# A change to a kernel

A Trainium2 kernel in Tile. Each change is traced through the code before it is run; then its result is given, and at the end why.

## The inputs

From the reference program:

~~~python
D_MODEL = 1024
BATCH = 1
SEQ = 256
DEPTH = 4
N_MIXERS = 3
HEAD_DIM = 64
ROT_DIM = HEAD_DIM // 4
ROPE_THETA = 500000.0
NORM_EPS = 1e-6
D_FF = 4 * D_MODEL
DIFF_HEADS = D_MODEL // (2 * HEAD_DIM)
DIFF_QK_WIDTH = DIFF_HEADS * 2 * HEAD_DIM
DIFF_V_DIM = 2 * HEAD_DIM
DIFF_IN = 2 * DIFF_QK_WIDTH + DIFF_HEADS * DIFF_V_DIM
DENSE_Q_BLOCK = 128
MOBA_HEADS = D_MODEL // HEAD_DIM
MOBA_BLOCK = 256
MOBA_TOPK = 3
MOBA_Q_CHUNK = 32
MOBA_IN = 3 * MOBA_HEADS * HEAD_DIM
SWA_HEADS = D_MODEL // HEAD_DIM
SWA_KV_HEADS = SWA_HEADS // 8
SWA_WINDOW = 128
SWA_Q_BLOCK = SWA_WINDOW
SWA_IN = (SWA_HEADS + 2 * SWA_KV_HEADS) * HEAD_DIM
N_DIFF = (DEPTH + 2) // 3
N_MOBA = (DEPTH + 1) // 3
N_SWA = DEPTH // 3
kernel_name = "hybrid_diff_moba_swa_sink_trunk"
_drawn_inputs = setup_inputs
def setup_inputs(seed: int = 0) -> dict:
    key = jax.random.key(seed)
    ks = jax.random.split(key, 24)
    f32 = jnp.float32
    nrm = lambda k, shape, scale: jax.random.normal(k, shape, f32) * scale
    x = jax.random.normal(ks[0], (BATCH, SEQ, D_MODEL), f32)
    positions = jnp.broadcast_to(jnp.arange(SEQ, dtype=jnp.int32)[None, :], (BATCH, SEQ))
    return {
        "x": x,
        "positions": positions,
        "attn_norm_g": 1.0 + nrm(ks[1], (DEPTH, D_MODEL), 0.02),
        "mlp_norm_g": 1.0 + nrm(ks[2], (DEPTH, D_MODEL), 0.02),
        "diff_w_in": nrm(ks[3], (N_DIFF, D_MODEL, DIFF_IN), D_MODEL ** -0.5),
        "diff_w_out": nrm(ks[4], (N_DIFF, DIFF_HEADS * DIFF_V_DIM, D_MODEL), (DIFF_HEADS * DIFF_V_DIM) ** -0.5),
        "diff_lam_q1": nrm(ks[5], (N_DIFF, HEAD_DIM), 0.1),
        "diff_lam_k1": nrm(ks[6], (N_DIFF, HEAD_DIM), 0.1),
        "diff_lam_q2": nrm(ks[7], (N_DIFF, HEAD_DIM), 0.1),
        "diff_lam_k2": nrm(ks[8], (N_DIFF, HEAD_DIM), 0.1),
        "diff_subln_g": 1.0 + nrm(ks[9], (N_DIFF, DIFF_V_DIM), 0.02),
        "moba_w_in": nrm(ks[10], (N_MOBA, D_MODEL, MOBA_IN), D_MODEL ** -0.5),
        "moba_w_out": nrm(ks[11], (N_MOBA, MOBA_HEADS * HEAD_DIM, D_MODEL), (MOBA_HEADS * HEAD_DIM) ** -0.5),
        "swa_w_in": nrm(ks[12], (N_SWA, D_MODEL, SWA_IN), D_MODEL ** -0.5),
        "swa_b_in": nrm(ks[13], (N_SWA, SWA_IN), 0.02),
        "swa_sinks": nrm(ks[14], (N_SWA, SWA_HEADS), 0.5),
        "swa_w_out": nrm(ks[15], (N_SWA, SWA_HEADS * HEAD_DIM, D_MODEL), (SWA_HEADS * HEAD_DIM) ** -0.5),
        "mlp_w_up": nrm(ks[16], (DEPTH, D_MODEL, D_FF), D_MODEL ** -0.5),
        "mlp_w_down": nrm(ks[17], (DEPTH, D_FF, D_MODEL), 0.5 * D_FF ** -0.5),
        "final_norm_g": 1.0 + nrm(ks[18], (D_MODEL,), 0.02),
    }
def setup_inputs(seed=0):
    import zlib
    import numpy as np
    out = dict(_drawn_inputs(seed))
    spreads = {}
    factors = {'mlp_norm_g': 3.19,
     'diff_subln_g': 3.591,
     'swa_b_in': 24.706,
     'swa_sinks': 20.581,
     'final_norm_g': 8.299}
    for name, (base, spread) in spreads.items():
        noise = np.random.default_rng([zlib.crc32(name.encode()), seed]).standard_normal(out[name].shape)
        drawn = base * np.exp(spread * noise) if base else spread * noise
        out[name] = __import__('jax').numpy.asarray(drawn.astype(out[name].dtype))
    for name, factor in factors.items():
        out[name] = (out[name] * factor).astype(out[name].dtype)
    return out
~~~

## The kernel

This version passes the check below. Parts that the changes do not touch are left out, as marked.

~~~python
import math
from contextlib import ExitStack
import numpy as np
import concourse.bass as bass
import concourse.tile as tile
from concourse import bass_isa, mybir
from concourse._compat import with_exitstack
from concourse.masks import make_identity
F32 = mybir.dt.float32
F32R = mybir.dt.float32r
I32 = mybir.dt.int32
AF = mybir.ActivationFunctionType
OP = mybir.AluOpType
AX = mybir.AxisListType
P = 128
D = 1024
S = 256
NT = S // P
DEPTH = 4
FF = 4096
HD = 64
# ... lines 22 to 25 left out
RAW = 4
SPLIT = 3
# ... lines 28 to 40 left out
def f(ap):
    return ap.bitcast(F32)
class Task:
    def __init__(self, engine, cost, do, after, lag, rank, take, order, name):
        self.lag, self.rank, self.order, self.name, self.ways = lag, rank, order, name, {engine: (cost, do)}
        self.after, self.take, self.gives, self.done = [x for x in after if x is not None], take or {}, [], 0.0
def after(x, engine):
    return x.lag if x.engine != engine else OWN if engine in ("DVE", "ACT") else 0.0
class Plan:
    def __init__(self, room):
        self.tasks, self.room, self.now, self.named = [], room, None, 0
    def add(self, engine, cost, do, after=(), lag=None, rank=1, take=None, named=True):
        lag = {"PE": 0.2, "POOL": 0.08}.get(engine, 0.13) if lag is None else lag
        t = Task(engine, cost, do, after, lag, rank, take, len(self.tasks), self.named if named else None)
        self.tasks.append(t)
        self.named += named
        return t
    def give(self, name, tasks, holder, i=0):
        back = [name, holder, i, len(tasks)]
        for t in tasks:
            t.gives.append(back)
    def forth(self, key):
        tokens = {k: [(0.0, x) for x in ids] for k, ids in self.room.items()}
        waits, ready, free, given = [len(t.after) for t in self.tasks], {}, {}, {}
        self.progress = 0.0
        def open_(t):
            t.from_ = {e: max([0.0] + [x.end + after(x, e) for x in t.after]) for e in t.ways}
            t.main = next(iter(t.ways))
            for engine in t.ways:
                ready.setdefault(engine, []).append(t)
# ... lines 71 to 117 left out
    def back(self, last):
        waits, ready, free, held = [len(t.before) for t in self.tasks], {}, {}, [0.0] * len(self.tasks)
# ... lines 120 to 151 left out
        last, found = self.forth(self.first_key), []
# ... lines 153 to 159 left out
        for self.now in sorted(self.tasks, key=lambda t: t.start):
            self.now.ways[self.now.engine][1]()
class Ordered:
    def __init__(self, tc, engine):
        self.tc, self.engine = tc, engine
# ... lines 165 to 170 left out
def trunk(ctx: ExitStack, tc: tile.TileContext, xT, gains, lams, swa_row, fng, weights, out):
    nc = tc.nc
    V, A, G, T = (Ordered(tc, x) for x in (nc.vector, nc.scalar, nc.gpsimd, nc.tensor))
    cst = ctx.enter_context(tc.tile_pool(name="cst", bufs=1))
    tiny = ctx.enter_context(tc.tile_pool(name="tiny", bufs=2))
    sb = ctx.enter_context(tc.tile_pool(name="sb", bufs=2))
    ps = ctx.enter_context(tc.tile_pool(name="ps", bufs=4, space=bass.MemoryType.PSUM))
    def bank(name, i=0):
        j = plan.now.got["wk"][i] if plan.now else 0
        return ps.tile([P, 512], F32, tag=f"wk{j}", name=name, bufs=1)
    def two_banks(name):
        return ps.tile([P, 2, 512], F32, tag="acc", name=name, bufs=2)
    def room(j, shape, name, dt=F32):
        return sb.tile(shape, dt, tag=f"slot{j}", name=name, bufs=1)
    def r3(n):
        return lambda t: t.rearrange("p (a b) -> p a b", a=n)
    plan = Plan({"wk": range(4), "acc": range(2), "raw": range(RAW), "w": range(SPLIT), "e": (4, 5),
                 "et": (6, 7, 12, 13), "q": (2, 3), "o": range(2), "ns": range(2), "sq": range(2)})
    add, give = plan.add, plan.give
    def act(n, do, after=(), more=0.0, **kw):
        return add("ACT", 0.105 + 0.00083 * n + more, do, after, **kw)
    def dve(n, do, after=(), more=0.0, **kw):
        return add("DVE", 0.072 + 0.00104 * n + more, do, after, **kw)
    PSUM, SCALED, SUMMED = -0.04, 0.09, 0.19
    def either(costs, to_act, to_dve, after=(), **kw):
# ... lines 196 to 199 left out
        A.activation(o, x, AF.Copy, scale=scale)
    def on_dve(o, x, scale):
        V.tensor_scalar(o, x, scale, None, op0=OP.mult)
    def pe(cost, do, after=(), rank=1, **kw):
        return add("PE", cost, do, after, rank=rank, **kw)
    main = [None, 0.0]
    def product(cost, do, after, take=None, named=True):
        main[0] = t = pe(cost, do, [*after, main[0]], 2, take=take, named=named)
        main[1] += cost
        t.done = main[1]
        return t
    def matmul(o, lhsT, rhs, start, stop):
        T.matmul(o, lhsT, rhs, start=start, stop=stop, skip_group_check=True)
    def transpose(o, x):
        T.transpose(o, x, ident)
    def mm3(o, lh, ll, rh, rl, start, stop):
        matmul(o, lh, rh, start, False)
# ... lines 217 to 245 stand in the diff
            s = slice(*self.cuts[h:h + 2])
            V.tensor_tensor(self.tiles["wlo"][:, s], self.tiles["raw"][:, s], f(self.tiles["whi"][:, s]), op=OP.subtract)
        def at(self, w, n, k):
            return r3(n)(self.tiles[("whi", "wlo")[w]])[:, k]
# ... lines 250 to 255 stand in the diff
        return pieces[-1]
    def release(x):
        give("w", [main[0]], x.hi[0])
    hT = [cst.tile([P, 512], F32, name=f"hT{j}") for j in range(4)]
    xv = xT.rearrange("(b p) t -> p b t", p=P)
    gn = cst.tile([P, 2 * DEPTH * 8 + 2 + NT], F32, name="gn")
    gv = gn[:, :2 * DEPTH * 8].rearrange("p (k l b) -> p k l b", k=2, l=DEPTH)
    sg = gn[:, 2 * DEPTH * 8:2 * DEPTH * 8 + 2]
    posi = gn[:, 2 * DEPTH * 8 + 2:].bitcast(I32)
    h_ready = [None] * 8
    def load_x(after):
        d = sum(x is not None for x in h_ready)
# ... lines 268 to 305 left out
    def rotary_tables():
        last = [add("GIVEN", 3.3, lambda: None, lag=0.0)]
        def tiny_op(do, more=0.05):
            last[:] = [dve(0, do, last, more, rank=4)]
        def small(do, more=0.0):
# ... lines 311 to 314 left out
        lo = cst.tile([P, NT, 8], F32, name="an_lo")
# ... lines 316 to 318 left out
        part = cst.tile([P, NT, 8], F32, name="turns_part")
        for turn, bits in ((2.0 ** 16 * math.pi, 10), (2.0 * math.pi, 9), (2.0 * math.pi, 20)):
            E, step = (G, small) if bits == 10 else (V, tiny_op)
            def less(x, c, E=E, step=step):
                if E is V:
                    step(lambda: V.scalar_tensor_tensor(x, q, -c, x, op0=OP.mult, op1=OP.add))
                else:
                    step(lambda: G.tensor_scalar(part, q, -c, None, op0=OP.mult))
                    step(lambda: G.tensor_tensor(x, x, part, op=OP.add))
# ... lines 328 to 344 left out
        tiny_op(lambda: V.scalar_tensor_tensor(ab, an, -1.0, an, op0=OP.mult, op1=OP.max))
        tiny_op(lambda: V.tensor_scalar(ab, ab, -1.0, math.pi / 2, op0=OP.mult, op1=OP.add))
        def sines():
            A.activation(sn, an, AF.Sin)
            A.activation(cc[:, :, 0:8], ab, AF.Sin)
        last[:] = [add("ACT", 1.6, sines, last, rank=4)]
        tiny_op(lambda: V.tensor_copy(cc[:, :, 8:16], cc[:, :, 0:8]))
        tiny_op(lambda: V.tensor_scalar(nsn, sn, -1.0, None, op0=OP.mult))
        return last[0]
    def lambdas(after):
        lam_init = [0.8 - 0.6 * math.exp(-0.3 * i) for i in (0, 3)]
        st = {}
        def load():
# ... lines 358 to 364 stand in the diff
        def last():
            V.tensor_tensor(nlam, st["ls"][:, 1], st["ls"][:, 0], op=OP.subtract)
            for s in range(2):
                V.tensor_scalar(nlam[:, s:s + 1], nlam[:, s:s + 1], -lam_init[s], None, op0=OP.add)
                V.tensor_scalar(sg[:, s:s + 1], sg[:, s:s + 1], 1.0 - lam_init[s], None, op0=OP.mult)
        a = add("DMA", 0.8, load, [after], lag=6.5)
        a = dve(512, first, [a], 0.2, rank=4)
        a = act(4, lambda: A.activation(st["ls"], st["ls"], AF.Exp), [a], 1.2, rank=4)
        return dve(0, last, [a], 0.4, rank=4)
    def rsqrt(y, x, n):
        t = tiny.tile([P, n], F32, tag="nw", name="nw", bufs=6)
        V.tensor_scalar(y.bitcast(I32), x.bitcast(I32), -0.5, 1597463007.0, op0=OP.mult, op1=OP.add)
# ... lines 377 to 381 left out
    class Normed:
        def __init__(self, gain):
            self.gain, self.both, self.acc = gain, [None] * 4, None
            self.x, self.r = (cst.tile([P, NT], F32, name=f"{x}{next(norms)}") for x in ("nx", "nr"))
            self.hi, self.lo, self.last = [None] * 8, [None] * 8, None
        def part(self, d, after, on_vector=False):
            j, b = d // 2, d % 2
            def high():
                if self.both[j] is None:
                    self.both[j] = sb.tile([P, 2, 2, S], F32R, tag=f"hg{j}", name=f"hg{j}", bufs=1)
                A.activation(self.both[j][:, b, 0], hT[j][:, S * b:S * b + S], AF.Copy, scale=self.gain[:, d:d + 1])
# ... lines 393 to 403 left out
        def sum(self, j, after, rank=1):
            st = {}
            def square():
                if j == 0:
                    self.acc = sb.tile([P, 512], F32, tag="acc2", name="acc2", bufs=1)
# ... lines 409 to 421 left out
        def row(self, rank=1):
            def do():
                self.s = sb.tile([P, S], F32, tag="rows", name="rows", bufs=1)
                G.partition_all_reduce(self.s, self.acc[:, :S], P, bass_isa.ReduceOp.add)
            held = add("DVE", 0.84, lambda: None, [self.last], lag=-0.84, rank=rank)
            return add("POOL", 1.95, do, [self.last, held], rank=rank)
        def column(self, rank=1):
            x = self.x
            def do():
                s = self.s.rearrange("p (t m) -> p t m", t=NT)
                V.tensor_tensor(s, s, ident[:, None, :].to_broadcast([P, NT, P]), op=OP.mult)
                V.tensor_reduce(x, s, axis=AX.X, op=OP.add)
                V.tensor_scalar(x, x, 1.0 / D, EPS, op0=OP.mult, op1=OP.add)
            return x, dve(512, do, [self.row(rank)], 0.48, rank=rank)
        def column_by_products(self):
            x = self.x
            st = {}
            def do():
                st["p"] = bank("p_sum")
                for t in range(NT):
                    matmul(st["p"][:, P * t:P * t + P], self.acc[:, P * t:P * t + P], ones, True, True)
            def done():
# ... lines 444 to 449 left out
        def factor(self, by_products):
# ... lines 451 to 454 left out
    PRODUCTS = ((0, 0), (1, 0), (0, 1))
    STEPS = (0.2267, 0.12)
    def proj(n, width):
        st, last = {}, []
# ... lines 459 to 465 left out
    def projected(n, w, st, ks, width=512, order=PRODUCTS):
        per, done = 2048 // width, []
        for at, (t, k, a, b) in enumerate((t, k, a, b) for k in ks for a, b in order for t in range(NT)):
            def do(t=t, k=k, a=a, b=b):
                if not st:
                    st["p"] = two_banks("p_in")
                matmul(st["p"][:, t, :width], n.both[k // 2][:, k % 2, a, P * t:P * t + P], w.at(b, per, k % per),
                       k + a + b == 0, k == 7 and (a, b) == order[-1])
# ... lines 474 to 476 left out
    def first_two(n):
        made, st, done, order = [], ({}, {}), ([], []), PRODUCTS[::2] + PRODUCTS[1:2]
        def load(y, h, parts, last):
            return add("DMA", 3.4 / parts, lambda: made[y].load(h, parts), last, lag=2.0, take={"raw": 1} if h == 0 else None)
        loads, last = [[] for _ in range(4)], []
# ... lines 482 to 487 left out
        for h in range(4):
            last = [load_x(last)]
            last = [load(2, h, 4, last)]
            loads[2] += last
        for h in range(2):
            last = [load(3, h, 2, last)]
            loads[3] += last
        for y in range(4):
            made.append(piece(parts=len(loads[y]), loads=loads[y], **{"cuts": (0, 512, 1024, 1536, 2048)} if y < 3 else {}))
        for k in range(4):
            for y in range(2):
                done[y].extend(projected(n, made[y], st[y], [k], order=order))
                if k == 3:
                    release(made[y])
        for y in range(2):
            done[y].extend(projected(n, made[2 + y], st[y], range(4, 8), order=order))
# ... lines 504 to 511 stand in the diff
        V.tensor_tensor(tb[:, :, :, 8:16], x[:, :, :, 0:8],
                        sn[:, :, None, :].to_broadcast([P, NT, nsub, 8]), op=OP.mult)
        V.tensor_tensor(x[:, :, :, 0:16], ta, tb, op=OP.add)
    def roped(x, nsub, after):
        return dve(96 * nsub, lambda: rope(x[0].rearrange("p t (s e) -> p t s e", e=HD), nsub), after, 0.34)
    COLS = (slice(1, 1 + P), slice(1 + P, 1 + 3 * P))
    def scores(q, k, both, mask, sinks, sums_of, after, begin=None):
        st = {}
        def products():
            st["p"] = [bank("p_s0"), bank("p_s1", 1)]
# ... lines 522 to 531 left out
        first = pe(0.85 if both else 1.07, products, after, take={"wk": 2, "e": 1})
# ... lines 533 to 561 left out
        st = {}
        def do():
            st["p"] = bank("p_t")
            for j in range(3):
                transpose(st["p"][:, P * j:P * j + P], e()[:, 1 + P * j:1 + P * j + P])
# ... lines 567 to 571 left out
    class Keys:
        def __init__(self, both, after):
# ... lines 574 to 587 left out
        st = {}
        def do():
            st["p"] = bank("p_qk")
            for b in range(n):
                for t in range(NT):
                    transpose(st["p"][:, S * b + P * t:S * b + P * t + P], src(b, t))
        a = pe(0.225 * n, do, after, take={"wk": 1})
        return (lambda: st["p"][:, :S * n].rearrange("p (b m) -> p b m", m=S)), a
    class Queries:
        def __init__(self, both, src, after):
            p, a = turn(src, 2, after)
            def high():
                j = plan.now.got["q"][0]
                self.high = sb.tile([P, 2, S], F32R, tag=f"u{j - 2}", name="qh", bufs=1)
                self.both = room(j, [P, 2, 2, S], "qhl", F32R)
                A.activation(self.high, p(), AF.Copy, scale=0.125)
# ... lines 604 to 619 left out
        def high():
            for h, s in enumerate(HALVES):
                A.activation(keys.tiles[0][s, :n, h, :], p()[s], AF.Copy)
# ... lines 623 to 629 left out
        hi = add("ACT", 0.36 + 0.0017 * S * n, high, [a])
        lo = dve(2 * S * n, low, [hi], 0.3)
# ... lines 632 to 634 left out
        def __init__(self, slot):
            self.slot, self.parts, self.l0, self.et, self.ready, self.turn = slot, [None] * 8, {}, {}, {}, {}
# ... lines 637 to 673 left out
                ss = st["ss"] = tiny.tile([P, 2 * NT], F32, tag="ss", name="ss")
# ... lines 675 to 681 left out
                V.scalar_tensor_tensor(st["ss"], st["ss"], 1.0 / P, el, op0=OP.mult, op1=OP.add)
# ... lines 683 to 694 left out
            def high():
                st["both"] = room(14 + g, [P, 2, 2, S], "oo", F32R)
                A.activation(st["both"][:, :, 0], r3(2)(st["q"]), AF.Copy, scale=gain)
            def low():
                V.scalar_tensor_tensor(st["both"][:, :, 1], r3(2)(st["q"]), gain, f(st["both"][:, :, 0]),
                                       op0=OP.mult, op1=OP.subtract)
# ... lines 701 to 716 left out
        def __init__(self, mask, sinks):
            self.parts, self.mask, self.sinks, self.et, self.ready, self.turn = [None] * 8, mask, sinks, {}, {}, {}
# ... lines 719 to 761 left out
            def high():
                st["both"] = room(14 + g, [P, 2, 2, S], "oo", F32R)
                A.activation(st["both"][:, :, 0], r3(2)(st["p"]), AF.Copy)
            def low():
                V.tensor_tensor(st["both"][:, :, 1], r3(2)(st["p"]), f(st["both"][:, :, 0]), op=OP.subtract)
# ... lines 767 to 784 left out
        for at, c in enumerate((0, 1, "v", 2, 3, "v")):
# ... lines 786 to 822 left out
    def windowed(n, r, keys):
        st = {}
        def load():
# ... lines 826 to 829 left out
        loaded = add("DMA", 2.0, load, [main[0]], lag=2.0)
        negated = dve(0, lambda: V.tensor_scalar(st["rest"][:, 272:288], st["rest"][:, 256:272], -1.0, None, op0=OP.mult),
                      [loaded])
        class Sinks:
            def __init__(self, b):
                self.b = b
# ... lines 836 to 839 left out
        for c, (width, other, pairs) in enumerate(((512, S, (0,)), (256, 0, (1,)), (512, 0, (2, 3)))):
            p, last, begin = proj(n, width)
            got, tile = [], [lambda: room(0, [P, NT, 512], "vkq"), lambda: sb.tile([P, NT, S], F32, tag="o", name="qn"),
# ... lines 843 to 870 left out
    def joined(o, p, after):
        st = {}
        def cross():
            st["c"] = r3(2)(sb.tile([P, 512], F32, tag="cross", name="cross"))
            A.activation(st["c"], p()[..., S:], AF.Copy)
        a = act(512, cross, after, PSUM, rank=-1)
        return dve(512, lambda: V.tensor_tensor(o(), p()[..., :S], st["c"], op=OP.add), [a], 0.1, rank=-1)
    def out_proj(parts, n):
        banks, adds, begins = {}, [], []
        for g in range(4):
# ... lines 881 to 884 left out
            for a, d in order:
                def do(a=a, d=d, w=w, g=g):
                    if d // 4 not in banks:
                        banks[d // 4] = two_banks(f"p_d{d // 4}")
                    c, x = slice(P * d, P * d + P), parts[2 * g + a][2]
                    mm3(banks[d // 4][:, d // 2 % 2, S * (d % 2):S * (d % 2) + S], w.at(0, 2, a)[:, c], w.at(1, 2, a)[:, c],
                        x(0), x(1), g + a + d % 2 == 0, g + a == 4)
                t = product(0.36, do, [*parts[2 * g + a][:2], w.ready(0, 2, a), w.ready(1, 2, a)],
                            {"acc": 1} if g + a == 0 and d % 4 == 0 else None)
                if g + a == 0 and d % 4 == 0:
                    begins.append(t)
                if g == 3 and a and d % 4 == 3:
                    for j in (d // 2 - 1, d // 2):
                        s = dve(512, lambda j=j: V.tensor_tensor(hT[j], banks[j // 2][:, j % 2], hT[j], op=OP.add), [t],
                                rank=3)
                        adds.append(s)
                        n.part(2 * j, [s])
                        n.part(2 * j + 1, [s])
# ... lines 903 to 910 stand in the diff
            turn = (0, 1) if g % 2 == 0 else (1, 0)
            order = [(b, part, k) for part in turn for b in range(2) for k in range(8)]
            if g == 0:
                order = [(b, part, 4 * q + k) for q in range(2) for part in turn for k in range(4) for b in range(2)]
            for at, (b, part, k) in enumerate(order):
                def do(b=b, part=part, k=k, w=w, st=st, turn=turn):
                    if not st:
# ... lines 918 to 930 stand in the diff
                V.scalar_tensor_tensor(st["u"], st["t"], 0.0, st["t"], op0=OP.max, op1=OP.mult)
            def high(st=st, g=g):
                st["both"] = room(g, [P, 2, 2, S], "uu", F32R)
# ... lines 934 to 944 stand in the diff
            st = {}
            def to():
                st["y"] = sb.tile([P, 512], F32, tag="y", name="y")
                return r3(2)(st["y"])
            def scaled():
                V.tensor_tensor(r3(2)(st["y"]), r3(2)(st["y"]), row[0][:, None, :].to_broadcast([P, 2, S]), op=OP.mult)
                V.tensor_tensor(hT[j], st["y"], hT[j], op=OP.add)
            a = joined(to, p, [last])
            s = dve(1024, scaled, [a, row[1]], 0.2)
            n.part(2 * j, [s])
            n.part(2 * j + 1, [s])
            n.sum(j, [s])
            give("acc", [a], begin)
        for d in range(8):
            if d % 2 == 0:
                st = {}
            for h in range(2):
                w = piece()
                for part, k in ((part, k) for part in ((0, 1), (1, 0))[h] for k in range(16)):
                    def do(d=d, h=h, k=k, part=part, w=w, st=st):
                        if not st:
                            st["p"] = two_banks("p_down")
                        block_step(st["p"][:, d % 2], w.at(part, 16, k), us[16 * h + k][1](), part,
                                   h + k + part == 0, h == 1 and part == 0 and k == 15)
                    at = d % 2 + h + k + part
                    t = product(STEPS[part], do, [us[16 * h + k][0], w.ready(part, 16, k)], {"acc": 1} if at == 0 else None)
                    begin = t if at == 0 else begin
# ... lines 972 to 974 left out
    def stream_by_tokens():
        res, squares, last = [], [], None
        ends = main[0]
        def turns(x):
            if x == 0:
                res.extend(room(16 + t, [P, D], f"res{t}") for t in range(NT))
            squares.append(sb.tile([P, 2, 512], F32, tag=f"hg{2 + x}", name="squares", bufs=1))
            for j in range(2):
                V.transpose(squares[x][:, j], hT[2 * x + j])
        def moved(x, a):
            of = squares[x][32 * a:32 * a + 32].rearrange("p j (b t q k) -> p t q (j b) k", b=2, t=NT, q=4)
            for t in range(NT):
                for q in range(4):
                    to = res[t][32 * q:32 * q + 32, 512 * x:512 * x + 512].rearrange("p (c a k) -> p a c k", c=4, a=4)
                    A.activation(to[:, a], of[:, t, q], AF.Copy)
        for x in range(2):
            z = dve(1024, lambda x=x: turns(x), [ends, last], 0.1, named=False)
# ... lines 992 to 998 stand in the diff
        x = cst.tile([P, NT], F32, name="fx")
        r = cst.tile([P, NT], F32, name="fr")
        last = []
        def load():
            last.extend(sb.tile([P, D], F32, tag=f"hg{t}", name=f"last{t}", bufs=1) for t in range(NT))
            st["grow"] = sb.tile([P, D], F32, tag="hg2", name="grow", bufs=1)
            nc.sync.dma_start(st["grow"], bcast(fng, D))
        loaded = add("DMA", 1.0, load, [factor[1], res[1]], lag=2.0)
        squares, gained, ends_of = {0: [], 1: []}, {0: [], 1: []}, {}
# ... lines 1008 to 1014 stand in the diff
                             accum_out=ss[:, t, part:part + 1])
            a = dve(hi - lo, scaled, [*after, res[1], loaded], 0.15)
            ends_of[t] = [a]
            if hi - lo > S or lo % 512 == 0:
                squares[t].append(act(hi - lo, square, [a], SUMMED))
            else:
                plan.named += 1
            gained[t].append(dve(hi - lo, lambda: V.tensor_tensor(
                last[t][:, lo:hi], res[0][t][:, lo:hi], st["grow"][:, lo:hi], op=OP.mult), [a]))
            return a
        def gathered(t, p, after):
            def do():
                y = res[0][t][:, 512:]
                V.scalar_tensor_tensor(y, p(), factor[0][:, t:t + 1], y, op0=OP.mult, op1=OP.add)
            return dve(512, do, [after, res[1]], 0.15, named=False)
        def send(t):
            o = slice(t, t + 1)
            rows = slice(P * t, P * t + P)
# ... lines 1033 to 1043 left out
            def left():
                A.activation(last[t][:, :384], last[t][:, :384], AF.Copy, scale=r[:, o])
                A.dma_start(out[rows, :384], last[t][:, :384])
            def right():
                V.tensor_scalar(last[t][:, 384:], last[t][:, 384:], r[:, o], None, op0=OP.mult)
                nc.sync.dma_start(out[rows, 384:], last[t][:, 384:])
            a = dve(0, mean, squares[t][:2], 0.05)
            if t:
                a = dve(256, rest, [a, *ends_of[t]], 0.15, named=False)
            a = add("POOL", 0.55, power, [a])
            if t:
                act(384, left, [a, *gained[t]], SCALED)
                dve(320, right, [a, *gained[t]], SCALED)
# ... lines 1057 to 1095 stand in the diff
    row = cst.tile([P, S], F32, name="row")
    n = Normed(gv[:, 0, 0, :])
    for i in range(DEPTH):
        parts = mixer_layer(i, n)
        if i == 0:
            plan.named = 617
        n = Normed(gv[:, 1, i, :])
        adds = out_proj(parts, n)
        held = {}
        def then(g):
# ... lines 1106 to 1108 left out
            if g == 2 and i + 1 < DEPTH:
                s = n.row()
                def do(n=n):
                    V.tensor_scalar(row, n.s, 1.0 / D, EPS, op0=OP.mult, op1=OP.add)
                    V.reciprocal(row, row)
                held["row"] = (row, dve(1700, do, [s], 0.15))
            elif g == 2:
                factor = cst.tile([P, NT], F32, name="factor")
                other = cst.tile([P, 1], F32, name="other")
                x, a = n.column()
                held["factor"] = (factor, dve(0, lambda: V.reciprocal(factor, x), [a]))
                add("POOL", 0.6, lambda: G.tensor_tensor(other, factor[:, :1], minus_half[:, :1], op=OP.pow),
# ... lines 1121 to 1133 stand in the diff
    q, k, v = by_pairs(a[..., :1024]), a[..., 1024:1152], a[..., 1152:]
    return np.concatenate([v, k, q[..., :256]], axis=-1), q[..., 256:512], q[..., 512:]
def weight_pieces(arr):
    out = []
    def rows(w):
        out.append(w.reshape(-1, P, w.shape[1]).transpose(1, 0, 2).reshape(P, 2048))
    for i in range(DEPTH):
# ... lines 1141 to 1148 left out
        else:
            q, k, v = (wi[:, 1024 * j:1024 * j + 1024] for j in range(3))
            qk = [np.concatenate([x[:, 256 * c:256 * c + 256] for x in (q, k)], axis=1) for c in range(4)]
# ... lines 1152 to 1154 left out
            for w, h in order:
                rows(w[512 * h:512 * h + 512])
        for g in range(4):
            rows(wo[256 * g:256 * g + 256])
        up, down = arr("mlp_w_up")[i], arr("mlp_w_down")[i]
        for g in range(16):
            rows(up[:, 256 * g:256 * g + 256])
        if i + 1 < DEPTH:
            for d in range(8):
# ... lines 1164 to 1172 stand in the diff
    from concourse.bass_utils import run_bass_kernel_spmd
    def arr(name):
        return np.asarray(inputs[name])
    def blocks(g):
        return np.ascontiguousarray(np.moveaxis(g.reshape(*g.shape[:-1], 8, P), -1, 0))
    given = {
        "xT": arr("x")[0].T,
        "gains": np.concatenate(
            [blocks(arr("attn_norm_g")).reshape(P, -1), blocks(arr("mlp_norm_g")).reshape(P, -1),
             arr("diff_subln_g").T, arr("positions")[0].reshape(NT, P).T.view(np.float32)], axis=1),
        "lams": np.stack([arr("diff_lam_" + x) for x in ("q1", "k1", "q2", "k2")]),
        "swa_row": np.concatenate(
# ... lines 1185 to 1190 left out
    for name, a in given.items():
        a = np.ascontiguousarray(a)
        arrays[f"in_{name}"] = a
        args.append(nc.dram_tensor(f"in_{name}", a.shape, mybir.dt.from_np(a.dtype), kind="ExternalInput").ap())
    args.append(nc.dram_tensor("out", (S, D), F32, kind="ExternalOutput").ap())
    with tile.TileContext(nc) as tc:
        trunk(tc, *args)
    res = run_bass_kernel_spmd(nc, [arrays], core_ids=[0])
    return np.asarray(res.results[0]["out"])[None]
~~~

## The check

Each version is built for the chip and then run in the instruction-level simulator with its race detector on. The run must end, and the outputs must be finite and agree with the reference within bounds. A version can fail by a data race, a semaphore race, a deadlock, NaN or inf, wrong values, a read of memory that it has not written, or a refusal by the build. The simulator fills memory that was never written with NaN and refuses most reads of bytes that still belong to an earlier tile. Tile gives a tile its slot at its first write; tiles of one tag take their slots in the order in which the code first writes them, while other ready work may be reordered; a deadlock over slots is found when the kernel is built.

## Change 1, to the kernel above

~~~diff
--- before.py
+++ after.py
@@ -217,29 +217,36 @@
         matmul(o, lh, rl, False, False)
         matmul(o, ll, rh, False, stop)
     class Piece:
-        def __init__(self, i, parts=1, loads=None, cuts=(0, 1024, 2048)):
+        def __init__(self, i, parts=1, loads=None, cuts=(0, 1024, 2048), split=True):
             self.i, self.hi, self.lo = i, [], []
             self.cuts, self.tiles = cuts, {}
             load = loads or []
             for h in range(len(load), parts):
                 load.append(add("DMA", 3.2 / parts, lambda h=h: self.load(h, parts), load[-1:], lag=2.0,
                                 take={"raw": 1} if h == 0 else None, named=h == 0))
-            for h, (lo, hi) in enumerate(zip(cuts, cuts[1:])):
-                got = load[(hi - 1) * parts // 2048]
-                a = act(hi - lo, lambda h=h: self.high(h), [got, *self.hi[-1:]], take={"w": 1} if h == 0 else None, rank=3)
+            self.got = [load[(hi - 1) * parts // 2048] for hi in cuts[1:]]
+            self.loaded = load[0]
+            if split:
+                self.split(self.got)
+                give("raw", self.lo[-1:], load[0])
+        def split(self, got):
+            self.hi, self.lo = [], []
+            for h, (lo, hi) in enumerate(zip(self.cuts, self.cuts[1:])):
+                a = act(hi - lo, lambda h=h: self.high(h), [got[h], *self.hi[-1:]], take={"w": 1} if h == 0 else None, rank=3)
                 b = dve(hi - lo, lambda h=h: self.low(h), [a], rank=3)
                 self.hi.append(a)
                 self.lo.append(b)
-            give("raw", self.lo[-1:], load[0])
         def load(self, h, parts):
             if h == 0:
-                self.tiles["raw"] = sb.tile([P, 2048], F32, tag="raw", name=f"raw{self.i}", bufs=RAW)
+                j = plan.now.got["raw"][0]
+                self.tiles["raw"] = sb.tile([P, 2048], F32, tag=f"raw{j}", name=f"raw{self.i}", bufs=1)
             s = slice(2048 * h // parts, 2048 * (h + 1) // parts)
             nc.sync.dma_start(self.tiles["raw"][:, s], weights[self.i, :, s])
         def high(self, h):
             if h == 0:
+                j = plan.now.got["w"][0]
                 for t in ("whi", "wlo"):
-                    self.tiles[t] = sb.tile([P, 2048], F32R, tag=t, name=f"{t}{self.i}", bufs=SPLIT)
+                    self.tiles[t] = sb.tile([P, 2048], F32R, tag=f"{t}{j}", name=f"{t}{self.i}", bufs=1)
             s = slice(*self.cuts[h:h + 2])
             A.activation(self.tiles["whi"][:, s], self.tiles["raw"][:, s], AF.Copy)
         def low(self, h):
@@ -250,6 +257,18 @@
         def ready(self, w, n, k):
             last = (k + 1) * 2048 // n
             return (self.hi, self.lo)[w][sum(c < last for c in self.cuts[1:])]
+    class Form(Piece):
+        def __init__(self, of, got, number):
+            self.i, self.cuts, self.tiles, self.of = number, of.cuts, {}, of
+            self.split(got)
+        def high(self, h):
+            self.tiles["raw"] = self.of.tiles["raw"]
+            super().high(h)
+    def less(o, x, y, after):
+        def do(h):
+            s = slice(1024 * h, 1024 * h + 1024)
+            V.tensor_tensor(o.tiles["raw"][:, s], x.tiles["raw"][:, s], y.tiles["raw"][:, s], op=OP.subtract)
+        return [dve(1024, lambda h=h: do(h), [x[h] for x in after], rank=3, named=False) for h in range(2)]
     pieces = []
     def piece(**kw):
         pieces.append(Piece(len(pieces), **kw))
@@ -358,7 +377,7 @@
             st["lv"] = sb.tile([P, 4, 2, HD], F32, tag="y", name="lv")
             nc.sync.dma_start(st["lv"], bcast(lams, 8 * HD))
         def first():
-            lp = st["lp"] = sb.tile([P, 2, 2, HD], F32, tag="ropea", name="lp")
+            lp = st["lp"] = sb.tile([P, 2, 2, HD], F32, tag="ropea", name="lp", bufs=1)
             st["ls"] = cst.tile([P, 2, 2], F32, name="ls")
             V.tensor_tensor(lp, st["lv"][:, 0::2], st["lv"][:, 1::2], op=OP.mult)
             V.tensor_reduce(st["ls"], lp, axis=AX.X, op=OP.add)
@@ -504,8 +523,8 @@
             release(made[2 + y])
         return [(lambda t, y=y: st[y]["p"][:, t], done[y][-NT:], done[y][0]) for y in range(2)]
     def rope(x, nsub):
-        ta = sb.tile([P, NT, nsub, 16], F32, tag="ropea", name="ropea")
-        tb = sb.tile([P, NT, nsub, 16], F32, tag="ropeb", name="ropeb")
+        ta = sb.tile([P, NT, nsub, 16], F32, tag="ropea", name="ropea", bufs=1)
+        tb = sb.tile([P, NT, nsub, 16], F32, tag="ropeb", name="ropeb", bufs=1)
         V.tensor_tensor(ta, x[:, :, :, 0:16], cc[:, :, None, :].to_broadcast([P, NT, nsub, 16]), op=OP.mult)
         V.tensor_tensor(tb[:, :, :, 0:8], x[:, :, :, 8:16],
                         nsn[:, :, None, :].to_broadcast([P, NT, nsub, 8]), op=OP.mult)
@@ -903,8 +922,42 @@
                     give("acc", adds[-2:], begins[d // 4])
             release(w)
         return adds
-    def up_proj(n, then):
-        us = []
+    class Sums:
+        def __init__(self, g, first, second):
+            self.ready, self.tiles = {}, {}
+            (a, x), (b, y) = first, second
+            tags = (("y", 2), ("y", 2), ("ropea", 1)) if g == 1 else (("o", 2), ("o", 2), ("ropeb", 1))
+            def half(of, i):
+                return r3(2)(of["u"])[:, :, P * i:P * i + P]
+            def open_():
+                both = room(g - 1, [P, 2, 2, 2, P], "uu", F32R)
+                self.tiles.update({"a": both[:, 0], 1: both[:, 1]})
+            def high_a():
+                open_()
+                A.activation(self.tiles["a"][:, 0], half(x, 0), AF.Copy)
+            def low_a():
+                V.tensor_tensor(self.tiles["a"][:, 1], half(x, 0), f(self.tiles["a"][:, 0]), op=OP.subtract)
+            hi = act(256, high_a, [a], named=False)
+            self.ready["a"] = dve(256, low_a, [hi], named=False)
+            def raw(i):
+                return f(self.tiles[i][:, 1])
+            def sums():
+                for i, (tag, bufs) in enumerate(tags):
+                    self.tiles[2 + i] = sb.tile([P, 2, 2, P], F32R, tag=tag, name="ss", bufs=bufs)
+                V.tensor_tensor(self.tiles[1][:, 1], half(x, 1), half(y, 1), op=OP.add)
+                V.tensor_tensor(self.tiles[2][:, 1], raw(1), half(x, 0), op=OP.subtract)
+            def others():
+                V.tensor_tensor(self.tiles[3][:, 1], half(x, 0), half(x, 1), op=OP.subtract)
+                V.tensor_tensor(self.tiles[4][:, 1], half(y, 0), raw(2), op=OP.subtract)
+            s = dve(512, sums, [a, b, hi], 0.15, named=False)
+            s = dve(512, others, [s], 0.15, named=False)
+            self.used = [s, self.ready["a"]]
+            for i in range(1, 5):
+                hi = act(256, lambda i=i: A.activation(self.tiles[i][:, 0], raw(i), AF.Copy), [s], named=False)
+                self.ready[i] = dve(256, lambda i=i: V.tensor_tensor(
+                    self.tiles[i][:, 1], raw(i), f(self.tiles[i][:, 0]), op=OP.subtract), [hi], named=False)
+    def up_proj(n, then, forms=None):
+        us, pair, read, done, used = [], {}, [None, None], [], {}
         for g in range(16):
             w = piece()
             st = {}
@@ -918,13 +971,15 @@
                         st["p"] = two_banks("p_up")
                     block_step(st["p"][:, b], w.at(part, 8, k)[:, P * b:P * b + P], n.both[k // 2][:, k % 2], part,
                                k == 0 and part == turn[0], k == 7 and part == turn[1])
-                t = product(STEPS[part], do, [n.lo[k], w.ready(part, 8, k)], {"acc": 1} if at == 0 else None)
+                held = [read[-2]] if forms is not None and at == 0 else []
+                t = product(STEPS[part], do, [n.lo[k], w.ready(part, 8, k), *held], {"acc": 1} if at == 0 else None)
                 begin = t if at == 0 else begin
             release(w)
             def sum_to(st=st):
                 st["t"] = sb.tile([P, 512], F32, tag="relu", name="relu")
                 return r3(2)(st["t"])
-            a = joined(sum_to, lambda st=st: st["p"], [t])
+            a = joined(sum_to, lambda st=st: st["p"], [t, *(done[-2:-1] if forms is not None else [])])
+            read.append(a)
             give("acc", [a], begin)
             def squared(st=st, g=g):
                 st["u"] = sb.tile([P, 512], F32, tag=f"u{g % 2}", name="u", bufs=1)
@@ -934,11 +989,25 @@
                 A.activation(st["both"][:, :, 0], r3(2)(st["u"]), AF.Copy)
             def low(st=st):
                 V.tensor_tensor(st["both"][:, :, 1], r3(2)(st["u"]), f(st["both"][:, :, 0]), op=OP.subtract)
-            a = dve(512, squared, [a])
+            done.append(dve(512, squared, [a, *(used[g - 2] if forms is not None and g > 1 else [])]))
+            a = done[-1]
+            if forms is not None and g < 4:
+                if g % 2:
+                    forms.append(Sums(g, pair, (a, st)))
+                pair = (a, st)
+                if g % 2 == 0:
+                    then(g)
+                    us += [None, None]
+                    continue
             a = act(512, high, [a])
             a = dve(512, low, [a])
+            used[g] = [a]
+            if forms and g in (1, 3):
+                used[g] = used[g - 1] = [a, *forms[-1].used]
             us += [(a, lambda st=st, b=b: st["both"][:, b]) for b in range(2)]
             then(g)
+        if forms is not None:
+            forms.append(read)
         return us
     def down_proj(us, n, row):
         def into(j, p, last, begin):
@@ -992,7 +1061,7 @@
             for a in range(4):
                 last = add("ACT", 1.7, lambda x=x, a=a: moved(x, a), [z], named=False)
         return res, last
-    def down_out(us, factor):
+    def down_out(us, factor, forms):
         st = {}
         res = stream_by_tokens()
         ss = cst.tile([P, NT, 4], F32, name="fss")
@@ -1008,7 +1077,7 @@
         def ended(t, p, lo, hi, part, after):
             def scaled():
                 y = res[0][t][:, lo:hi]
-                V.scalar_tensor_tensor(y, p(), factor[0][:, t:t + 1], y, op0=OP.mult, op1=OP.add)
+                V.scalar_tensor_tensor(y, p()[:, lo % 512:lo % 512 + hi - lo], factor[0][:, t:t + 1], y, op0=OP.mult, op1=OP.add)
             def square():
                 sq = sb.tile([P, 512], F32, tag="sq", name="sq")
                 A.activation(sq[:, :hi - lo], res[0][t][:, lo:hi], AF.Square, scale=1.0 / math.sqrt(D),
@@ -1057,39 +1126,138 @@
             else:
                 act(D, whole, [a, *gained[t]], SCALED)
                 plan.named += 1
+        b11, b12 = piece(split=False), piece(split=False)
+        early = [piece()]
+        b22 = piece(split=False)
+        early.append(piece())
+        b21 = piece(split=False)
+        early += [piece(), piece()]
+        got11, got12, got22, got21 = (x.got for x in (b11, b12, b22, b21))
+        part, read = {}, forms[-1]
+        part[1] = Form(b11, got11, 1)
+        t1 = less(b11, b12, b11, [got12, part[1].lo])
+        part[5] = Form(b11, t1, 5)
+        t3 = less(b12, b22, b12, [got22, t1])
+        t2 = less(b11, b22, b11, [got22, part[5].lo])
+        part[6] = Form(b11, t2, 6)
+        part[7] = Form(b12, t3, 7)
+        part[3] = Form(b22, got22, 3)
+        t4 = less(b11, b21, b11, [got21, part[6].lo])
+        part[4] = Form(b11, t4, 4)
+        part[2] = Form(b21, got21, 2)
+        give("raw", [part[4].lo[1]], b11.loaded)
+        give("raw", [part[7].lo[1]], b12.loaded)
+        give("raw", [part[3].lo[1], t2[1], t3[1]], b22.loaded)
+        give("raw", [part[2].lo[1], t4[1]], b21.loaded)
+        left = {1: "a", 2: (0,), 3: 4, 4: (1,), 5: 1, 6: 2, 7: 3}
+        sums, at, begin, began, z = {}, {}, {}, set(), None
+        def bank_of(x):
+            if x not in sums:
+                if x in (1, 5, 3, 8):
+                    sums[x] = bank(f"p_{x}")
+                else:
+                    both = two_banks("p_last")
+                    sums.update({y: both[:, j] for j, y in enumerate((6, 7) if x in (6, 7) else (2, 4))})
+            return sums[x]
+        def taken(x):
+            if x in begin:
+                return None
+            for y in ((x,) if x in (1, 5, 3, 8) else (6, 7) if x in (6, 7) else (2, 4)):
+                begin[y] = None
+            return {"wk": 1} if x in (1, 5, 3, 8) else {"acc": 1}
+        def start(x):
+            new = x not in began
+            began.add(x)
+            return new
+        def strassen(i):
+            nonlocal z
+            w = part[i]
+            for k in range(4):
+                g, b = k // 2, k % 2
+                form, new = left[i], start(i)
+                def do(k=k, g=g, b=b, form=form, new=new):
+                    if isinstance(form, tuple):
+                        u, s = us[4 * g + 2 + b][1](), slice(P * form[0], P * form[0] + P)
+                        hi, lo = u[:, 0, s], u[:, 1, s]
+                    else:
+                        x = forms[g].tiles[form]
+                        hi, lo = x[:, 0, b], x[:, 1, b]
+                    mm3(bank_of(i), hi, lo, w.at(0, 4, k), w.at(1, 4, k), new, False)
+                need = us[4 * g + 2 + b][0] if isinstance(form, tuple) else forms[g].ready[form]
+                take = taken(i)
+                z = product(0.68, do, [need, w.ready(1, 4, k), *(read[-1:] if i == 6 else [])], take, named=False)
+                if take:
+                    begin[i] = z
+                at[i] = z
+            release(w)
+        def plain(w, c, q, last):
+            nonlocal z
+            ends = []
+            steps = [(t, k, 0, 512) for k in range(4) for t in range(NT)]
+            if c and last:
+                steps = [(0, k, 0, 512) for k in range(4)] + [(1, k, x, x + S) for x in (0, S) for k in range(4)]
+            for t, k, lo, hi in steps:
+                apart, x = c and last and t, ((2, 4), (3, 8))[c][t]
+                new = k == 0 if apart else start(x)
+                def do(t=t, k=k, lo=lo, hi=hi, apart=apart, new=new, x=x):
+                    if apart and lo + k == 0:
+                        sums.update({(1, x): bank("p_end", x // S) for x in (0, S)})
+                    u, s = us[4 * q + k][1](), slice(P * t, P * t + P)
+                    mm3((sums[1, lo] if apart else bank_of(x))[:, lo:hi], u[:, 0, s], u[:, 1, s],
+                        w.at(0, 4, k)[:, lo:hi], w.at(1, 4, k)[:, lo:hi], new, last and k == 3)
+                take = {"wk": 2} if apart and lo + k == 0 else None if apart else taken(x)
+                z = product(0.68 if hi - lo > S else 0.36, do, [us[4 * q + k][0], w.ready(1, 4, k), *(read[-2:-1] if take and x == 2 else [])],
+                            take, named=lo == 0)
+                if take and not apart:
+                    begin[x] = z
+                if last and k == 3:
+                    ends.append((t, lo, hi, z))
+            release(w)
+            return ends
+        def shared():
+            x = {}
+            def first():
+                for y, tag in enumerate(("cross", "cross", "relu")):
+                    x[y] = sb.tile([P, 512], F32, tag=tag, name="common")
+                A.activation(x[0], sums[1], AF.Copy)
+            def into(t, c, y):
+                o = res[0][t][:, 512 * c:512 * c + 512]
+                return lambda: V.scalar_tensor_tensor(o, x[y], factor[0][:, t:t + 1], o, op0=OP.mult, op1=OP.add)
+            def add_to(y, p, z):
+                return lambda: V.tensor_tensor(x[y], sums[p], x[z], op=OP.add)
+            a = act(512, first, [at[1], res[1]], PSUM, named=False)
+            give("wk", [a], begin[1])
+            ready = [dve(512, lambda: into(0, 0, 0)(), [a, factor[1]], named=False)]
+            a = dve(512, add_to(0, 6, 0), [*ready, at[6]], named=False)
+            b = dve(512, add_to(1, 5, 0), [a, at[5]], named=False)
+            ready.append(dve(512, lambda: into(0, 1, 1)(), [b], named=False))
+            a = c = dve(512, add_to(0, 7, 0), [b, at[7]], named=False)
+            ready.append(dve(512, lambda: into(1, 0, 0)(), [a], named=False))
+            a = dve(512, add_to(2, 5, 0), [a], named=False)
+            give("wk", [a], begin[5])
+            ready.append(dve(512, lambda: into(1, 1, 2)(), [a], named=False))
+            return ready
+        strassen(1)
+        strassen(5)
+        plain(early[0], 0, 2, False)
+        strassen(6)
+        strassen(7)
+        plain(early[1], 0, 3, False)
+        strassen(3)
+        strassen(4)
+        plain(early[2], 0, 4, False)
+        strassen(2)
+        ready = shared()
+        plain(early[3], 0, 5, False)
         for c in range(2):
-            banks, ends = {}, []
-            for q in range(8):
-                w = piece()
-                steps = [(t, k) for k in range(4) for t in range(NT)]
-                steps = [(t, k, 0, 512) for t, k in steps]
-                if q == 7 and c:
-                    steps = [(0, k, 0, 512) for k in range(4)] + [(1, k, x, x + S) for x in (0, S) for k in range(4)]
-                for at, (t, k, lo, hi) in enumerate(steps):
-                    apart = c and q == 7 and t
-                    def do(t=t, k=k, w=w, q=q, c=c, banks=banks, lo=lo, hi=hi, apart=apart):
-                        if apart and lo + k == 0:
-                            banks.update({(1, x): bank("p_end", x // S) for x in (0, S)})
-                        if not banks:
-                            if c:
-                                banks.update({x: bank("p_last", x) for x in range(NT)})
-                            else:
-                                both = two_banks("p_last")
-                                banks.update({x: both[:, x] for x in range(NT)})
-                        u, s = us[4 * q + k][1](), slice(P * t, P * t + P)
-                        mm3(banks[(1, lo) if apart else t][:, lo:hi], u[:, 0, s], u[:, 1, s], w.at(0, 4, k)[:, lo:hi], w.at(1, 4, k)[:, lo:hi],
-                            (k if apart else q + k) == 0, q + k == 10)
-                    z = product(0.68 if hi - lo > S else 0.36, do, [us[4 * q + k][0], w.ready(1, 4, k)],
-                                {("wk" if c else "acc"): 2 if c else 1} if q + at == 0 else
-                                {"wk": 2} if apart and lo + k == 0 else None, named=lo == 0)
-                    if c and q == 6 and t and k == 3:
-                        before_end = gathered(t, lambda banks=banks: banks[1], z)
-                    if q == 7 and k == 3:
-                        ends.append((t, lo, hi, z))
-                release(w)
-            for t, lo, hi, z in ends:
-                ended(t, lambda t=t, lo=lo, hi=hi, banks=banks: banks[(1, lo) if (1, lo) in banks and t else t][:, lo:hi],
-                      512 * c + lo, 512 * c + hi, c + (lo > 0), [ends[-1][-1]] if c == 0 else [z, before_end] if t else [z])
+            for q in range(6 - 4 * c, 8):
+                ends = plain(piece(), c, q, q == 7)
+                if c and q == 6:
+                    before_end = gathered(1, lambda: sums[8], z)
+            for t, lo, hi, end in ends:
+                ended(t, lambda t=t, lo=lo, hi=hi, c=c: sums[1, lo] if c and t else sums[((2, 4), (3, 8))[c][t]],
+                      512 * c + lo, 512 * c + hi, c + (lo > 0),
+                      [*ready, *([ends[-1][-1]] if c == 0 else [end, before_end] if t else [end])])
                 if c and hi == 512:
                     send(t)
     made = {}
@@ -1121,13 +1289,24 @@
                     [held["factor"][1]])
             elif g == 3 and i + 1 == DEPTH:
                 plan.named += 8
-        us = up_proj(n, then)
+        forms = [] if i + 1 == DEPTH else None
+        us = up_proj(n, then, forms)
         if i + 1 < DEPTH:
             n = Normed(gv[:, 0, i + 1, :])
             down_proj(us, n, held["row"])
         else:
-            down_out(us, held["factor"])
+            down_out(us, held["factor"], forms)
     plan.run()
+    ts=sorted([t for t in plan.tasks if t.engine=='PE'],key=lambda t:t.start)
+    e=0; tot=0
+    for t in ts:
+        g=t.start-e
+        if g>0.02:
+            tot+=g
+            why=max(t.after,key=lambda x:x.end+(x.lag if x.engine!='PE' else 0),default=None)
+            print('GAP %.2f at %.2f o%s why %s o%s'%(g,e,t.name,why and why.engine,why and why.name))
+        e=max(e,t.end)
+    print('GAPTOT %.2f pe end %.2f all %.2f'%(tot,e,max(t.end for t in plan.tasks)))
 def by_pairs(a):
     return np.moveaxis(a.reshape(*a.shape[:-1], 2, 8, HD), -3, -2).reshape(a.shape)
 def swa_columns(a):
@@ -1164,9 +1343,10 @@
                 for h in range(2):
                     rows(down[2048 * h:2048 * h + 2048, P * d:P * d + P])
         else:
-            for c in range(2):
-                for q in range(8):
-                    rows(down[512 * q:512 * q + 512, 512 * c:512 * c + 512])
+            a, b = (np.concatenate([down[x:x + 256], down[x + 512:x + 768]]) for x in (0, 256))
+            at = [down[512 * q:512 * q + 512, 512 * c:512 * c + 512] for c in range(2) for q in range(2, 8)]
+            for w in (a[:, :512], a[:, 512:], at[0], b[:, 512:], at[1], b[:, :512], *at[2:]):
+                rows(w)
     return out
 def kernel(**inputs):
     import concourse.bacc as bacc
~~~

### Trace

1. Hunks in order.
 - `Piece` splits its constructor. Raw tags become `raw{j}` and split tags `whi{j}`/`wlo{j}`, all with bufs=1 and j from plan tokens.
 - `Form` and `less` build differences of weights in the raw tiles.
 - `ropea`/`ropeb` drop to bufs=1.
 - `Sums` builds token-side sums in slots 0 and 2 and in tags y, o, ropea and ropeb.
 - `up_proj` adds edges and skips the split for g=0 and g=2.
 - `ended` slices its source.
 - `down_out` is rewritten as seven products plus plain ones, on wk and acc banks.
 - A plan printout is added, and the host reorders the weight pieces.

2. Algebra. A11, A21 are x halves 0 and 1; A12, A22 are y halves.
 - The sums are S1=A21+A22 (tile 1), S2=S1-A11 (tile 2), S3=A11-A21 (tile 3) and S4=A12-S2 (tile 4).
 - On the weight side, `less(b11,b12,b11)` gives T1=B12-B11, `less(b12,b22,b12)` gives T3=B22-B12, `less(b11,b22,b11)` gives T2=B22-T1, and `less(b11,b21,b11)` gives B21-T2.
 - P4 thus carries the sign that lets it be added.
 - C11=P1+P2. C12=P1+P6+P5+P3. C21=P1+P6+P7+P4. C22=P1+P6+P7+P5.
 - In `shared`, x0=P1 goes to (0,0). Then x0+=P6, and x1=P5+x0 goes to (0,1). Then x0+=P7 goes to (1,0), and x2=P5+x0 goes to (1,1). Banks 2, 3, 4 hold P2, P3, P4. All four outputs match.

3. Indices.
 - `us` is [None,None] for g=0, entries 2,3 for g=1, None at 4,5, and entries 6,7 for g=3. `us[4*g+2+b]` gives 2,3,6,7, never None. Plain q=2 reads us[8..11], which are ff rows 1024-1535.
 - Host order is B11, B12, (c0,q2), B22, (c0,q3), B21, (c0,q4), (c0,q5), then c0 q6,q7 and c1 q2..q7. Piece creation gives the same order, with `early` as q2..q5. `Form` does not append to `pieces`.
 - Chunk k of `a` is rows 0-255 for k=0,1 and 512-767 for k=2,3, matching forms[0] and forms[1].

4. Can a raw tile be overwritten before its readers finish?
 - t1 half h follows `part[1].lo[h]`, and t3 follows t1, which read b12.
 - t2 follows `part[5].lo`, and t4 follows `part[6].lo`.
 - The gives cover the last reader: b11 part 4, b12 part 7, b22 part 3 plus t2 and t3, b21 part 2 plus t4. The release edges close this.

5. Raw and split supply.
 - b11, b12, early0 and b22 fill the four raw slots. early0 gives its slot after its split, then early1, then b21. T4 needs b21, and b11 is held until part 4.
 - Split slots number three. The order of splits is chosen by `forth`, whose body is left out. The product chain is 1, 5, early0, 6, 7, early1, 3, 4, early2, 2, early3. A feasible order exists; which one the planner takes is not shown.

6. `plan.now.got["w"][0]` is read only at h==0, in the task with take w. The raw load is alike, including the one in `first_two`. `Form.high` sets `tiles["raw"]` before `super().high(h)`. No missing key.

7. u tiles, tag `u{g%2}`, bufs=1.
 - The g=2 `squared` waits on `used[0]`, set at g=1 to the split of y plus `forms[-1].used`. That is `others` (after `sums`) and `ready["a"]` (after `high_a`).
 - g=3 waits on used[1], g=4 on used[2], g=5 on used[3]. Each key exists by then. Every reader is emitted before the next tile of the tag.

8. Sums tiles.
 - Each is [P,2,2,P], 512 elements or 2048 bytes. Tag y has two buffers for tiles 2 and 3, and ropea one for tile 4. The same holds for o and ropeb.
 - Earlier users of these tags precede `up_proj` through the product chain. ropea at nsub 8 was 2 x 1 KiB and is now 1 x 2 KiB, so there is no growth. `rope` and `first` use their tiles inside one closure on one engine.
 - `room(g-1)` has 1024 elements like other `uu` tiles, and slots 0 and 2 are skipped by `high`. `sums` waits on `hi`, which ran `open_`.

9. PSUM.
 - Products 1, 5, 3, 8 take a wk bank each; (2,4) and (6,7) take the two acc pairs. Banks 1 and 5 are given back in `shared`, and `p_end` takes two.
 - The acc pairs wait on `read[-2]` and `read[-1]`.
 - `start(x)` is true once per bank and covers 512 columns. The Trainium skill's PSUM page says a starting matmul clears written bits over its bank, and no second start falls in a live bank. In `p_end`, each half has its own bank and starts at k=0.
 - Bank 8 for t=1 takes q2..q6 and is read by `gathered`. q7 goes to `p_end`.

10. `ended` slices `lo % 512`. For lo=768 it takes columns 256:512 of `(1,256)`, the columns written. For lo=512 it takes 0:256 or 0:512. Shapes agree. `*ready` orders shared additions before the squares are taken.

11. Precision. `sums` writes `self.tiles[1][:, 1]`, an F32R tile, then reads it as `raw(1)`.
 - The hi/lo scheme needs a write to F32R to round. Does the sum then lose its low part? If the DVE write rounds like the ACT one, hi equals the stored sum and lo is zero.
 - The e1 error in S1 cancels: e1(T2+T1-B22)=0. What remains is -e2·T1+e4·B22 and similar terms: one F32R rounding per sum, over a quarter of the hidden width, in the last layer only.
 - This is a real loss against the three-product scheme, but a small one. The check's bound is not printed. Nothing later amplifies it except the final norm, which keeps it relative.

12. `cross`/`relu` tiles in `shared`: two cross and one relu, bufs 2 each by default, written after `at[1]` and `res[1]`. The earlier `joined` tiles come from g=14 and g=15, with higher urgency and earlier readiness. `add_to(0,6,0)` waits for `ready[0]`, and in-place elementwise adds are aligned. One PSUM input per vector instruction holds: `sums[p]` with an SBUF operand.

13. The printout uses only task fields and runs after the plan. It gives no device instruction.

14. Weighing. Algebra, indices, tile reuse, gives and banks all close. Two points stay open: the planner's unseen token choice (step 5) and the rounded sums (step 11), which would be finite small errors. The riskiest new access is the raw tile rewritten in place by `less`, closed by `part[1].lo`, `part[5].lo` and `part[6].lo` in its `after`. The forecast is a pass, with wrong values as the chief alternative.

Verdict before the run: it passes the check (chance of passing: 61 in 100).

### Result

The version read memory that it had not written, or went out of bounds.

~~~text
RuntimeError: Attempt to read data for sbuf tensor res0_10342 (id: 1383) accessed memory that's potentially conflicting with
  - oo_9068 (line 184, id: 1220)
~~~

## Trying a fix

A read of `res0` meets bytes still belonging to `oo_9068`. Both come from `room`: `oo` takes slot 14+g, so g=2 uses slot 16, as does `res0`. The read thus precedes a write of `res0`. `stream_by_tokens` fills it with `moved(x, a)`; each `a` writes 32 columns of every 128. All four tasks follow only `z`, yet `last`, returned as `res[1]`, names only the a=3 task. The others have no successor, so the planner likely ranks them last. Formerly the readers came after the long plain products; `shared`, added by the change, reads at `into(0, 0, 0)` after product 1 and `res[1]`. `res[1]` must mean every move is emitted. Chaining the moves supplies that to `shared`, `gathered`, `ended`, the second `turns` and the load that reuses `hg2`.

~~~diff
--- before.py
+++ after.py
@@ -1060,5 +1060,5 @@
             z = dve(1024, lambda x=x: turns(x), [ends, last], 0.1, named=False)
             for a in range(4):
-                last = add("ACT", 1.7, lambda x=x, a=a: moved(x, a), [z], named=False)
+                last = add("ACT", 1.7, lambda x=x, a=a: moved(x, a), [z, last], named=False)
         return res, last
     def down_out(us, factor, forms):
~~~

Each move now follows the previous one, and the second `turns` already follows the first four, so `res[1]` stands for all eight. The first `last` is None, which `Task` drops; no cycle, tile or named task is added. `shared` may start later, holding wk banks longer, but their gives do not depend on later products. The rounded sums of step 11 could still fail the value bounds, and the planner's new order is unseen. A pass is likelier than not. Chance of passing: 71 in 100.

The patched version passed the check.

The run confirms that the chain cures the fault; the patched version was not run on a chip. It fixes the order of moves that share one engine. Through it the second `turns`, which waited on the fourth move alone, also follows all of the first four. Handing on all of the moves would serve too. The planner's ranking was a guess at left-out lines, and the message names neither the reading task nor the late move, so those two are inferred from the edges. "their gives do not depend on later products" is false: the give for product 5 waits on `at[6]` and `at[7]`.

## Why change 1 failed

The rule is in the code: `after` orders only the tasks listed, and `plan.run` issues closures by planned start. A handle that names one of several siblings protects a reader from that one alone. Before the change no printed edge kept all the moves ahead of the first reader, only those with a=3; that its distance did so for the others is inferred, since the planner's lines are left out.

A chip would be harmed (not run): Tile keeps the issued order of accesses to the same bytes, so the add would take old `oo` bytes in the columns not yet moved, and the late `moved` would then overwrite the sum there.

The trace in hindsight. The edges that step 12 ("written after `at[1]` and `res[1]`") and step 10 (`*ready`) name are there, but neither step asked whether `res[1]` meant that all of `res` was filled. No step opened `stream_by_tokens`.

That loop also stands in the kernel before the change. There the first reader of `res` was `ended` for c=0, after `ends[-1][-1]`, the end of eight plain pieces. After the change, the last two `into` calls need nothing later in the product chain than `at[7]`, which ends products 1, 5, 6 and 7 and one plain piece, and the first call needs only `at[1]` on the product side. Asking who writes `res` before this moved read would have shown the gap. Step 14 was therefore wrong to count tile reuse as closed: the writes of `res0` were not all ordered before its reads.

Step 4's "The release edges close this" leaves a gap of the same kind: the gives name only second halves, such as `part[4].lo[1]` and `t2[1]`, and no printed edge puts `part[4].lo[0]` or `t2[0]` before them. The kernel's own `give("raw", self.lo[-1:], load[0])` is alike, and the patched version passed with these gives.

Step 11 also overclaims. The rounding error e1 of S1 cancels only in C12. C21 keeps e1·T2, and C22 keeps e1·(T2+T1) = e1·B22. The patched version keeps the same writes to F32R tiles, so whatever rounding they bring did not fail the check.

To carry over. When a change adds a read of a buffer to a planned kernel, or moves one earlier, list every task that writes the bytes read and check that the tasks the read waits on, taken together, include or follow all of them, especially where a loop reassigns one variable.
